# A change to a kernel

A Trainium2 kernel in raw Bass. Each change is traced through the code before it is run; then its result is given, and at the end why.

## The inputs

From the reference program:

~~~python
D_MODEL = 1024
BATCH = 1
SEQ = 256
DEPTH = 2
EPS = 1e-6
CONV_WIDTH = 4
LRU_WIDTH = D_MODEL // 2
LRU_BLOCKS = 8
LRU_BLOCK = LRU_WIDTH // LRU_BLOCKS
LRU_C = 8.0
ATT_HEAD_DIM = 64
ATT_Q_HEADS = (D_MODEL // 2) // ATT_HEAD_DIM
ATT_KV_HEADS = 2
ATT_GROUPS = ATT_Q_HEADS // ATT_KV_HEADS
ATT_Q_WIDTH = ATT_Q_HEADS * ATT_HEAD_DIM
ATT_KV_WIDTH = ATT_KV_HEADS * ATT_HEAD_DIM
WINDOW = 128
ROPE_THETA = 10000.0
EVEN_IN_COLS = 2 * LRU_WIDTH + ATT_Q_WIDTH + 2 * ATT_KV_WIDTH
EVEN_MIX_WIDTH = LRU_WIDTH + ATT_Q_WIDTH
D_FF_DENSE = 2816
GDN_HEADS = 8
GDN_HEAD_DIM = 128
GDN_WIDTH = GDN_HEADS * GDN_HEAD_DIM
GDN_CHUNK = 64
ODD_IN_COLS = 4 * GDN_WIDTH + 2 * GDN_HEADS
N_EXPERTS = 8
TOP_K = 2
D_FF_EXPERT = 3584
N_EVEN = (DEPTH + 1) // 2
N_ODD = DEPTH // 2
HEAD_DIM = 64
N_HEADS = D_MODEL // HEAD_DIM
HEADS_A = (N_HEADS * 3) // 8
HEADS_B = N_HEADS // 4
HEADS_C = N_HEADS - HEADS_A - HEADS_B
D_A = HEADS_A * HEAD_DIM
D_B = HEADS_B * HEAD_DIM
CONV_A_WIDTH = 31
def setup_inputs(seed=0):
    out = dict(first_inputs(seed))
    for name, value in second_inputs(seed + 1).items():
        if name != "x":
            out[name + "_2"] = value
    return out
def setup_inputs(seed=0):
    import zlib
    import numpy as np
    out = dict(_drawn_inputs(seed))
    spreads = {}
    factors = {'e_k_norm': 7.249}
    for name, (base, spread) in spreads.items():
        noise = np.random.default_rng([zlib.crc32(name.encode()), seed]).standard_normal(out[name].shape)
        drawn = base * np.exp(spread * noise) if base else spread * noise
        out[name] = jnp.asarray(drawn.astype(out[name].dtype))
    for name, factor in factors.items():
        out[name] = (out[name] * factor).astype(out[name].dtype)
    return out
~~~

## The kernel

This version passes the check below. Parts that the changes do not touch are left out, as marked.

~~~python
from contextlib import ExitStack
import numpy as np
import concourse.bass as bass
from concourse import mybir
F32 = mybir.dt.float32
F32R = mybir.dt.float32r
I32 = mybir.dt.int32
ALU = mybir.AluOpType
ACT = mybir.ActivationFunctionType
AX = mybir.AxisListType
P = 128
SEQ, D = 256, 1024
NT = SEQ // P
KT = D // P
HALF = 512
EPS = 1e-6
LN_EPS = 1e-5
LRU = 512
LT = LRU // P
CONV = 4
HQ, HKV, DH = 8, 2, 64
HK = HQ + HKV
LRU_C = 8.0
NEG = -1e30
DFF = 2816
FU = 256
NU = DFF // FU
PIECE = KT * FU
GH = 8
NLEV = 7
NE, FE = 8, 3584
FC = 512
NC = FE // FC
DA, DB, DC = 384, 256, 384
AT = DA // P
TAPS_A, TAPS_C = 31, 3
HB = 4
LAYERS2 = 2
def columns(items):
    at, where = 0, {}
    for name, width in items:
        where[name] = (at, at + width)
        at += width
    return where, at
CONST_COLS, CONST_W = columns([
# ... lines 46 to 48 left out
SMALL_COLS, SMALL_W = columns([
# ... lines 50 to 60 left out
class Signals(dict):
    def __init__(self, nc, ctx):
        super().__init__()
        self.nc, self.ctx = nc, ctx
    def __missing__(self, name):
        self[name] = self.ctx.enter_context(self.nc.semaphore(name))
        return self[name]
def bc(ap, axis, n):
    ap = ap.unsqueeze(axis)
    shape = list(ap.shape)
    shape[axis] = n
    return ap.to_broadcast(shape)
class Place:
    pass
def place(nc, ctx, w):
    m = Place()
    def sb(name, width, dt=F32):
        return ctx.enter_context(nc.sbuf_tensor(name, [P, width], dt))
    def cut(t, at, *dims):
        n = 1
        for d in dims:
            n *= d
        ap = t[:, at:at + n]
        if len(dims) == 2:
            return ap.rearrange("p (a b) -> p a b", b=dims[1])
        if len(dims) == 3:
            return ap.rearrange("p (a b c) -> p a b c", b=dims[1], c=dims[2])
        return ap
    m.w = w
    m.sig = Signals(nc, ctx)
    m.ps = [ctx.enter_context(nc.psum_tensor(f"bank{i}", [P, HALF], F32)) for i in range(8)]
    m.mslot = [sb(f"mslot{i}", KT * HALF) for i in range(4)]
# ... lines 93 to 108 left out
    R = 23600
    with nc.sbuf_tensor("scratch", [P, R], F32) as scratch:
# ... lines 111 to 119 left out
def split_product(pe, out, stationary, moving, start, stop):
    pe.matmul(out, stationary[0], moving[0], start=start, stop=False)
    pe.matmul(out, stationary[0], moving[1], start=False, stop=False)
    return pe.matmul(out, stationary[1], moving[0], start=False, stop=stop)
def mix_blocks(w):
    def cols(t, a, b):
        return t[:, a:b].rearrange("(k p) n -> p k n", p=P), b - a
# ... lines 127 to 138 left out
B_EVEN, B_ODD, B_SECOND = 0, 6, 16
def mblock(m, i):
    width = m.blocks[i][1]
    return m.mslot[i % 4][:, 0:KT * width].rearrange("p (k n) -> p k n", n=width)
def load_block(sp, m, i):
    if i >= 4:
        block_used(sp, m, i - 4)
    if i >= B_SECOND and i < B_SECOND + 4:
        sp.wait_ge(m.sig["r_end"], 1)
    sp.dma_start(mblock(m, i), m.blocks[i][0]).then_inc(m.sig[f"m_in{i % 4}"], 16)
def block_used(eng, m, i):
    eng.wait_ge(m.sig[f"m_used{i % 4}"], i // 4 + 1)
def block_in(pe, m, i):
    pe.wait_ge(m.sig[f"m_in{i % 4}"], 16 * (i // 4 + 1))
def ffn_piece(kind, u):
    if isinstance(u, int) and u == 0 and kind != "down":
        return {"gate": 0, "up": 1}[kind]
    if isinstance(u, int) and u == NU - 1 and kind == "down":
        return 3 * NU - 1
    return 3 * u + {"gate": -1, "down": 3, "up": 1}[kind]
KINDS = {"gate": 0, "up": 1, "down": 2}
def ffn_load(sp, m, v, w_gate, w_up, w_down, between):
    s = m.sig
    g = w_gate.rearrange("(k p) f -> p k f", p=P)
    up = w_up.rearrange("(k p) f -> p k f", p=P)
    dn = w_down.rearrange("(k p) n -> p k n", p=P)
    inner = lambda i: m.fslot[i].rearrange("p (k f) -> p k f", k=KT)
    def free(kind, u):
        if isinstance(u, int) and u == 0:
            if v > 0:
                sp.wait_ge(s["f_lo"], 3 * NU * (v - 1) + ffn_piece(kind, NU - 1) + 1)
        elif isinstance(u, int):
            sp.wait_ge(s["f_lo"], 3 * NU * v + ffn_piece(kind, u - 1) + 1)
        elif kind == "down":
            sp.wait_ge(s["f_lo"], 3 * NU * v + 3 * u + 1)
        else:
            sp.wait_ge(s["f_lo"], 3 * NU * v + 3 * u - {"gate": 3, "up": 1}[kind])
    def gate_up(u):
        free("gate", u)
        sp.dma_start(inner(0), g[:, :, bass.ds(u * FU, FU)]).then_inc(s["f_gin"], 16)
        free("up", u)
        sp.dma_start(inner(1), up[:, :, bass.ds(u * FU, FU)]).then_inc(s["f_uin"], 16)
    def down(u):
        free("down", u)
        sp.dma_start(m.fslot[2].rearrange("p (k n) -> p k n", n=D),
                     dn[:, bass.ds(u * (FU // P), FU // P), :]).then_inc(s["f_din"], 16)
# ... lines 185 to 269 left out
def out_pe(pe, m, i, yT):
    s = m.sig
    for half in range(2):
        block_in(pe, m, i + half)
        for t in range(NT):
            for k in range(KT):
                last = pe.matmul(m.ps[4 + 2 * t + half][:, :], yT[:, k, t * P:(t + 1) * P],
                                 mblock(m, i + half)[:, k, :], start=(k == 0), stop=(k == KT - 1))
            if t == NT - 1:
                last.then_inc(s[f"m_used{(i + half) % 4}"], 1)
            else:
                last.then_inc(s["o_done"], 1)
def out_dve(dve, m, i, n, scale=1.0):
    s = m.sig
    for half in range(2):
        for t in range(NT):
            if t == NT - 1:
                block_used(dve, m, i + half)
            else:
                dve.wait_ge(s["o_done"], 2 * n + half + 1)
            r = m.res[:, t, half * HALF:(half + 1) * HALF]
            last = dve.tensor_tensor(r, m.ps[4 + 2 * t + half][:, :], r, ALU.add)
    last.then_inc(s["res_ready"], 1)
def ffn_pe(pe, m, v):
    s, at = m.sig, v * NU
    def parts(kind, n):
        i = KINDS[kind]
        return [t[i][:, :].rearrange("p (k n) -> p k n", n=n) for t in (m.whi, m.wlo)]
    def split_in(kind, u):
        pe.wait_ge(s["f_lo"], 3 * at + ffn_piece(kind, u) + 1)
    def inner(kind, bank, done):
        hi, lo = parts(kind, FU)
        for j in range(FU // P):
            cols = slice(j * P, (j + 1) * P)
            for k in range(KT):
                last = split_product(pe, m.ps[bank][:, j * SEQ:(j + 1) * SEQ], (hi[:, k, cols], lo[:, k, cols]),
                                     (m.xh[:, k, :], m.xl[:, k, :]), start=(k == 0), stop=(k == KT - 1))
        last.then_inc(s[done], 1)
    def gate(u):
        split_in("gate", u)
        if not (v == 0 and isinstance(u, int) and u == 0):
            pe.wait_ge(s["f_silu"], u + at)
        inner("gate", 0, "f_gdone")
    def up(u):
        split_in("up", u)
        if not (v == 0 and isinstance(u, int) and u == 0):
            pe.wait_ge(s["f_h"], u + at)
        inner("up", 1, "f_udone")
    def down(u, first=False, final=False):
        split_in("down", NU - 1 if final else u)
        pe.wait_ge(s["f_h"], u + at + 1)
        hi, lo = parts("down", D)
        hh, hl = (t[:, :].rearrange("p (k t) -> p k t", t=SEQ) for t in (m.hh, m.hl))
        for k in range(FU // P):
            for t in range(NT):
                for half in range(2):
                    cols, tok = slice(half * HALF, (half + 1) * HALF), slice(t * P, (t + 1) * P)
                    last = split_product(pe, m.ps[4 + 2 * t + half][:, :], (hh[:, k, tok], hl[:, k, tok]),
                                         (hi[:, k, cols], lo[:, k, cols]),
                                         start=first and k == 0, stop=final and k == FU // P - 1)
        last.then_inc(s["f_ddone"], 1)
# ... lines 331 to 333 left out
    down(0, first=True)
# ... lines 335 to 340 left out
def ffn_parts_free(eng, m, v, kind, u):
    if not (v == 0 and isinstance(u, int) and u == 0):
        eng.wait_ge(m.sig[f"f_{kind[0]}done"], u + v * NU)
def ffn_hi(act, m, v, kind, u):
    i, at = KINDS[kind], v * NU
    act.wait_ge(m.sig[f"f_{kind[0]}in"], (u + at) * 16 + 16)
    ffn_parts_free(act, m, v, kind, u)
    act.activation(m.whi[i][:, :], m.fslot[i], ACT.Copy).then_inc(m.sig["f_hi"], 1)
def ffn_lo(dve, m, v, kind, u):
    i, at = KINDS[kind], v * NU
    dve.wait_ge(m.sig["f_hi"], 3 * at + ffn_piece(kind, u) + 1)
    ffn_parts_free(dve, m, v, kind, u)
    dve.tensor_tensor(m.wlo[i][:, :], m.fslot[i], m.whi[i][:, :], ALU.subtract).then_inc(m.sig["f_lo"], 1)
def ffn_act(act, m, v):
    s, at = m.sig, v * NU
    silu = ffn_silu(m)
    def one(u):
        act.wait_ge(s["f_gdone"], u + at + 1)
        if not (v == 0 and isinstance(u, int) and u == 0):
            act.wait_ge(s["f_h"], u + at)
        act.activation(silu, m.ps[0][:, :], ACT.Silu).then_inc(s["f_silu"], 1)
    one(0)
    ffn_hi(act, m, v, "gate", 1)
# ... lines 364 to 372 left out
def ffn_silu(m):
    return m.xT.rearrange("p k t -> p (k t)")[:, 0:HALF]
def ffn_dve(dve, m, v, scale):
    s, at = m.sig, v * NU
    silu, h = ffn_silu(m), m.xT.rearrange("p k t -> p (k t)")[:, HALF:2 * HALF]
    def hidden(u):
        dve.wait_ge(s["f_udone"], u + at + 1)
        dve.wait_ge(s["f_silu"], u + at + 1)
        dve.tensor_tensor(h, m.ps[1][:, :], silu, ALU.mult)
        dve.drain()
        if not (v == 0 and isinstance(u, int) and u == 0):
            dve.wait_ge(s["f_ddone"], u + at)
        dve.tensor_copy(m.hh[:, :], h)
        dve.drain()
        dve.tensor_tensor(m.hl[:, :], h, m.hh[:, :], ALU.subtract).then_inc(s["f_h"], 1)
# ... lines 388 to 400 left out
        for half in range(2):
# ... lines 402 to 404 left out
def softplus_head(dve, x, neg, mag):
    dve.tensor_scalar(neg, x, -1.0, None, ALU.mult)
    dve.drain()
    return dve.tensor_tensor(mag, x, neg, ALU.max)
# ... lines 409 to 428 left out
def steps(names):
    value, seen = {}, []
    for i, name in enumerate(names.split()):
        seen.append(name)
        value[name, seen.count(name)] = i + 1
    return value
E_DVE = steps("lamabs xc ms qk L kTd pev pev nm u2 ylru pn pTd pTd pTd od")
E_ACT = steps("lamexp gl gl sd rs rs rs rs rs rs rs rs qTa qTa a th beta exp pTa pTa pTa oa")
# ... lines 437 to 460 left out
    for i, bank in ((0, 0), (1, 2)):
# ... lines 462 to 478 left out
    for bank, name, done in ((0, "w_a", "e_r"), (2, "w_i", "e_i")):
# ... lines 480 to 492 left out
    def score(n, h, bank, at):
        rows = slice((h % 2) * DH, (h % 2 + 1) * DH)
        return pe.matmul(m.ps[bank][:, at:at + (n + 1) * P], e.qT[rows, h // 2, n * P:(n + 1) * P],
                         e.kT[rows, h // (HQ // HKV), 0:(n + 1) * P], start=True, stop=True)
# ... lines 497 to 541 left out
    for bank, out, bias, wait in ((0, e.rg, "b_a", "e_r"), (2, e.gi, "b_i", "e_i")):
# ... lines 543 to 563 left out
    for i, bank in ((1, 4), (3, 6), (5, 0)):
# ... lines 565 to 580 left out
    raw = [m.ps[j // 2][:, (j % 2) * SEQ:(j % 2 + 1) * SEQ] for j in range(LT)]
# ... lines 582 to 634 left out
    for half in range(2):
# ... lines 636 to 669 left out
    for i, bank in ((2, 5), (4, 7), (6, 1)):
# ... lines 671 to 681 left out
    o.K, o.BK, o.Q, o.QD, o.BGK, o.BV, o.KD, o.knT, o.bkT, o.qnT, o.qdT, o.dec, o.gb, o.TT, o.S = buf[:15]
# ... lines 683 to 691 left out
def heads4(bank):
    return bank[:, :].rearrange("p (h e) -> p h e", h=4)
def odd_pe(pe, m):
# ... lines 695 to 701 left out
    for b in range(6):
# ... lines 703 to 712 left out
        if b == 2:
            pe.wait_ge(s["d_g"], 1)
            pe.matmul(m.ps[1][:, 0:16], c["upto"], o.v["g"], start=True, stop=True)
            pe.matmul(m.ps[1][:, 16:32], c["ones"], o.v["g"], start=True, stop=True).then_inc(s["d_G"], 1)
    pe.wait_ge(s["d_Gs"], 1)
    for half in range(2):
# ... lines 719 to 739 left out
        for part, bank in ((0, 4), (1, 6), (2, 0)):
# ... lines 741 to 749 left out
        for src, bank in back:
# ... lines 751 to 755 left out
        for rhs, bank in ((o.bkT, 4), (o.qnT, 6)):
# ... lines 757 to 841 left out
def odd_norm_act(act, m, o, t):
    act.wait_ge(m.sig["d_oss"], t + 1)
    th = slice(t * GH, (t + 1) * GH)
    act.activation(o.v["osd"][:, th], o.v["oss"][:, th], ACT.Sqrt).then_inc(m.sig["d_osd"], 1)
# ... lines 846 to 857 left out
    for half in range(2):
        block_used(act, m, B_ODD + 6 + half)
    for half in range(2):
# ... lines 861 to 875 left out
        for i, (out, bank) in enumerate(((o.knT, 4), (o.qnT, 0))):
# ... lines 877 to 912 left out
def odd_dve(dve, m):
    s, o, c = m.sig, odd_mem(m), m.c
    v = o.v
    def th(name, t):
        return v[name][:, t * GH:(t + 1) * GH]
# ... lines 918 to 931 left out
    for b in range(6):
        block_used(dve, m, B_ODD + b)
        raw = [m.ps[2 + 2 * (b % 2) + j // 2][:, (j % 2) * SEQ:(j % 2 + 1) * SEQ] for j in range(4)]
        w = [m.s["oconv_w"][:, (4 * b + j) * CONV:(4 * b + j + 1) * CONV] for j in range(4)]
        for j in range(4):
            dve.tensor_scalar(o.qkvT[:, 4 * b + j, :], raw[j], w[j][:, CONV - 1:CONV], None, ALU.mult)
        for lag in range(1, CONV):
            dve.drain()
            for j in range(4):
                x = o.qkvT[:, 4 * b + j, lag:SEQ]
                dve.scalar_tensor_tensor(x, raw[j][:, 0:SEQ - lag], w[j][:, CONV - 1 - lag:CONV - lag], x,
                                         ALU.mult, ALU.add)
        dve.drain().then_inc(s["d_conv"], 1)
# ... lines 945 to 950 left out
    for t in range(NT):
# ... lines 952 to 990 left out
        dve.wait_ge(s["d_dec"], t + 1)
        for i, (out, bank) in enumerate(((o.LT, 4), (o.AT, 6))):
            dve.wait_ge(s["d_kk"], 2 * t + i + 1)
            if t == 1 and i == 0:
# ... lines 995 to 1015 left out
        if t == 0:
            dve.wait_ge(s["d_U"], 1)
            dve.tensor_copy(o.gb, bc(th("g", 1), 2, P)).then_inc(s["d_gb"], 1)
            dve.wait_ge(s["d_Ua"], 1)
        else:
            dve.wait_ge(s["d_WS"], 1)
            dve.wait_ge(s["d_Ua"], 2)
# ... lines 1023 to 1040 left out
    dve.tensor_tensor(x, x, bc(m.s["out_gain"], 1, GH), ALU.mult)
    dve.drain()
    dve.tensor_tensor(x, x, o.sg[:, t, :].rearrange("p (h e) -> p h e", h=GH), ALU.mult)
    dve.wait_ge(s["d_osd"], t + 1)
    dve.reciprocal(o.v["orr"][:, th], o.v["osd"][:, th])
    dve.drain()
    dve.tensor_tensor(x, x, bc(o.v["orr"][:, th], 2, P), ALU.mult).then_inc(s["d_on"], 1)
STEPS = 2 * NE + 1
PAIRS = 3 * NC
PE_AHEAD, LO_AHEAD = 3, 8
def moe_pair(kind, c):
    def place_of(c):
        if kind == "down":
            return PAIRS - 1 if isinstance(c, int) and c == NC - 1 else 3 * c + 4
        if isinstance(c, int) and c == 0:
            return 0 if kind == "gate" else 1
        return 3 * c - 1 if kind == "gate" else 3 * c
    first = 2 * place_of(c if isinstance(c, int) else 1) % 3
    return place_of(c), (first, (first + 1) % 3)
def moe_done(q, kind, c):
    return 2 * (q * PAIRS + moe_pair(kind, c)[0]) + 2 + PE_AHEAD
def moe_mem(m):
    r = Place()
    flat = lambda t: t.rearrange("p k t -> p (k t)")
    r.xgh, r.xgl = (flat(t)[:, 0:KT * P].rearrange("p (k t) -> p k t", k=KT) for t in (m.xh, m.xl))
    free_1, free_2 = 6 * PIECE + KT * P, 6 * PIECE + KT * SEQ + KT * P
    r.y = m.scr(free_1, D)
    r.oh = m.scr(free_2, NT, P)
    r.ohg = m.scr(free_2 + 256, NT, P)
    r.ohT = m.scr(free_2 + 512, SEQ)
    r.silu, r.h = flat(m.xT)[:, 0:FC], flat(m.xT)[:, FC:2 * FC]
    r.hh, r.hl = (t[:, :].rearrange("p (j t) -> p j t", j=FC // P) for t in (m.hh, m.hl))
    r.wg, r.wu = (m.mslot[i].rearrange("p (k n) -> p k n", k=KT) for i in range(2))
    r.wd = [m.mslot[2 + i].rearrange("p (k n) -> p k n", k=FC // P) for i in range(2)]
    at = [0]
    def tiny(n):
        at[0] += n
        return m.tiny(at[0] - n, n)
    te = lambda ap: ap.rearrange("p (t e) -> p t e", t=NT)
    r.lg, r.eq, r.sel1, r.sel2, r.sel, r.lg2, r.gate, r.rk1 = (te(tiny(NT * NE)) for _ in range(8))
    r.m1, r.m2, r.best, r.ex, r.w1, r.w2 = (tiny(NT) for _ in range(6))
    r.most, r.over = tiny(1), tiny(1)
    r.rank = te(tiny(NT * STEPS))
    r.gates = te(tiny(NT * STEPS))
    return r
def moe_load(sp, m):
    s, r, w = m.sig, moe_mem(m), m.w
    wg = w["o_moe_w_gate"][0].rearrange("e (k p) f -> e p k f", p=P)
    wu = w["o_moe_w_up"][0].rearrange("e (k p) f -> e p k f", p=P)
    wd = w["o_moe_w_down"][0].rearrange("e (k p) n -> e p k n", p=P)
    def free(q, pair):
        sp.wait_ge(s["r_lo"], 2 * (q * PAIRS + pair) + 2 + LO_AHEAD)
    def gate_up(q, e, c, gate_before, up_before):
        free(q, gate_before)
        sp.dma_start(r.wg, wg[bass.ds(e, 1), :, :, bass.ds(c * FC, FC)].rearrange("e p k f -> p (e k) f")).then_inc(s["r_gin"], 16)
        free(q, up_before)
        sp.dma_start(r.wu, wu[bass.ds(e, 1), :, :, bass.ds(c * FC, FC)].rearrange("e p k f -> p (e k) f")).then_inc(s["r_uin"], 16)
    def down(q, e, c, slot, before):
        free(q, before)
        sp.dma_start(r.wd[slot], wd[bass.ds(e, 1), :, bass.ds(c * (FC // P), FC // P), :]
                     .rearrange("e p k n -> p (e k) n")).then_inc(s[f"r_din{slot}"], 16)
    def later(q, e, c, slot):
        gate_up(q, e, c, 3 * (c - 1) - 1, 3 * (c - 1))
        down(q, e, c, slot, 3 * (c - 2) + 4)
    def expert(q, e):
        gate_up(q, e, 0, 3 * (NC - 1) - 1 - PAIRS, 3 * (NC - 1) - PAIRS)
        down(q, e, 0, 0, -1)
        gate_up(q, e, 1, 0, 1)
        down(q, e, 1, 1, -2)
        with sp.Fori(1, 3) as j:
            later(q, e, 2 * j, 0)
            later(q, e, 2 * j + 1, 1)
        later(q, e, NC - 1, 0)
    sp.wait_ge(s["r_q"], 1)
    rounds = sp.value_load(m.q_int[0:1, 1:2], min_val=1, max_val=2)
    with sp.Fori(0, rounds) as n:
        with sp.Fori(0, NE) as e:
            expert(n * NE + e, e)
def moe_steps(eng, m):
    eng.wait_ge(m.sig["r_q"], 1)
    return eng.value_load(m.q_int[0:1, 0:1], min_val=NE, max_val=2 * NE)
def moe_pe(pe, m):
    s, r, c = m.sig, moe_mem(m), m.c
    router = m.s["router"].rearrange("p (k e) -> p k e", k=KT)
    for t in range(NT):
        for k in range(KT):
            last = pe.matmul(m.ps[0][:, t * NE:(t + 1) * NE], m.xT[:, k, t * P:(t + 1) * P], router[:, k, :],
                             start=(k == 0), stop=(k == KT - 1))
    last.then_inc(s["r_lg"], 1)
    pe.wait_ge(s["r_sel"], 1)
    pe.matmul(m.ps[1][:, 0:NE], c["before"], r.sel[:, 0, :], start=True, stop=True)
    pe.matmul(m.ps[1][:, NE:2 * NE], c["ones"], r.sel[:, 0, :], start=True, stop=False)
    pe.matmul(m.ps[1][:, NE:2 * NE], c["before"], r.sel[:, 1, :], start=False, stop=True)
    pe.matmul(m.ps[1][:, 16:24], c["ones"], r.sel[:, 0, :], start=True, stop=False)
    pe.matmul(m.ps[1][:, 16:24], c["ones"], r.sel[:, 1, :], start=False, stop=True).then_inc(s["r_rank"], 1)
    pe.drain().then_inc(s["r_used"], PE_AHEAD)
    steps = moe_steps(pe, m)
    def gather(n):
        pe.wait_ge(s["r_oh"], n + 1)
        for k in range(KT):
            for t in range(NT):
                last = pe.matmul(m.ps[k // 4][:, (k % 4) * P:(k % 4 + 1) * P], m.xn[:, t, k * P:(k + 1) * P],
                                 r.oh[:, t, :], start=(t == 0), stop=(t == NT - 1))
        last.then_inc(s["r_gath"], 1)
    def pieces(q, kind, c, k):
        pair, places = moe_pair(kind, c)
        for half in range(2):
            n = 2 * (q * PAIRS + pair) + half
            pe.wait_ge(s["r_lo"], n + 1 + LO_AHEAD)
            yield half, [t[places[half]][:, :].rearrange("p (k n) -> p k n", k=k) for t in (m.whi, m.wlo)]
    def inner(q, bank, kind, c):
        for half, (hi, lo) in pieces(q, kind, c, KT // 2):
            for j in range(KT // 2):
                k = half * KT // 2 + j
                last = split_product(pe, m.ps[bank][:, :], (r.xgh[:, k, :], r.xgl[:, k, :]),
                                     (hi[:, j, :], lo[:, j, :]), start=(k == 0), stop=(k == KT - 1))
            last.then_inc(s["r_used"], 1)
    def turn(i):
        pe.wait_ge(s["r_h"], i + 2)
        for j in range(FC // P):
            last = pe.transpose(m.ps[2][:, j * P:(j + 1) * P], r.h[:, j * P:(j + 1) * P], c["ident"])
        last.then_inc(s["r_hT"], 1)
    def down(q, ch, first=False, final=False):
        pe.wait_ge(s["r_hTd"], q * NC + ch + 1)
        for half, (hi, lo) in pieces(q, "down", ch, FC // P // 2):
            for j in range(FC // P // 2):
                k = half * FC // P // 2 + j
                for side in range(2):
                    cols = slice(side * HALF, (side + 1) * HALF)
                    last = split_product(pe, m.ps[3 + side][:, :], (r.hh[:, k, :], r.hl[:, k, :]),
                                         (hi[:, j, cols], lo[:, j, cols]),
                                         start=first and k == 0, stop=final and k == FC // P - 1)
            last.then_inc(s["r_used"], 1)
    def chunk(q, ch, first=False):
        pe.wait_ge(s["r_silu"], q * NC + ch)
        inner(q, 0, "gate", ch)
        turn(q * NC + ch - 1)
        inner(q, 1, "up", ch)
        down(q, ch - 1, first=first)
    gather(0)
    with pe.Fori(0, steps) as q:
        pe.wait_ge(s["r_xgd"], q + 1)
        inner(q, 0, "gate", 0)
        inner(q, 1, "up", 0)
        pe.wait_ge(s["r_add"], q + 1)
        for t in range(NT):
            last = pe.transpose(m.ps[7][:, t * P:(t + 1) * P], r.ohg[:, t, :], c["ident"])
        last.then_inc(s["r_ohT"], 1)
        chunk(q, 1, first=True)
        with pe.Fori(2, NC) as ch:
            chunk(q, ch)
        turn(q * NC + NC - 1)
        down(q, NC - 1, final=True)
        gather(q + 1)
        pe.wait_ge(s["r_ohTa"], q + 1)
        pe.wait_ge(s["r_ya"], q + 1)
        pe.wait_ge(s["r_yd"], q + 1)
        for t in range(NT):
            for half in range(2):
                pe.matmul(m.ps[(5, 6, 7, 2)[2 * t + half]][:, :], r.ohT[:, t * P:(t + 1) * P],
                          r.y[:, half * HALF:(half + 1) * HALF], start=True, stop=True).then_inc(s["r_scat"], 1)
    pe.drain().then_inc(s["r_end"], 1)
def moe_act(act, m):
    s, r = m.sig, moe_mem(m)
    act.wait_ge(s["r_e"], 1)
    act.activation(r.ex, r.ex, ACT.Exp).then_inc(s["r_ed"], 1)
    steps = moe_steps(act, m)
    def gathered(n):
        act.wait_ge(s["r_gath"], n + 1)
        for k in range(KT):
            last = act.activation(r.xgh[:, k, :], m.ps[k // 4][:, (k % 4) * P:(k % 4 + 1) * P], ACT.Copy,
                                  scale=m.s["g3"][:, k:k + 1])
            if k % 4 == 3:
                last.then_inc(s["r_xga"], 1)
    def hi(q, kind, c, raw, arrived, chunks):
        pair, places = moe_pair(kind, c)
        act.wait_ge(s[arrived], chunks * 16)
        for half in range(2):
            act.wait_ge(s["r_used"], 2 * (q * PAIRS + pair) + half - 2 + PE_AHEAD)
            act.activation(m.whi[places[half]][:, :], raw[:, half * PIECE:(half + 1) * PIECE],
                           ACT.Copy).then_inc(s["r_hi"], 1)
    def gate_up(q, c):
        hi(q, "gate", c, m.mslot[0], "r_gin", q * NC + c + 1)
        hi(q, "up", c, m.mslot[1], "r_uin", q * NC + c + 1)
    def silu(q, c):
        act.wait_ge(s["r_used"], moe_done(q, "gate", c))
        act.wait_ge(s["r_h"], q * NC + c + 1)
        act.activation(r.silu, m.ps[0][:, :], ACT.Silu).then_inc(s["r_silu"], 1)
    def chunk(q, c, slot, chunks):
        gate_up(q, c)
        silu(q, c)
        hi(q, "down", c - 1, m.mslot[2 + slot], f"r_din{slot}", chunks)
    gathered(0)
    with act.Fori(0, steps) as q:
        gate_up(q, 0)
        silu(q, 0)
        act.wait_ge(s["r_ohT"], q + 1)
        act.activation(r.ohT, m.ps[7][:, 0:SEQ], ACT.Copy).then_inc(s["r_ohTa"], 1)
        chunk(q, 1, 0, q * 4 + 1)
        chunk(q, 2, 1, q * 3 + 1)
        with act.Fori(1, 3) as j:
            chunk(q, 2 * j + 1, 0, q * 4 + j + 1)
            chunk(q, 2 * j + 2, 1, q * 3 + j + 1)
        hi(q, "down", NC - 1, m.mslot[2], "r_din0", q * 4 + 4)
        act.wait_ge(s["r_used"], moe_done(q, "down", NC - 1))
        act.activation(r.y[:, 0:HALF], m.ps[3][:, :], ACT.Copy).then_inc(s["r_ya"], 1)
        gathered(q + 1)
def moe_dve(dve, m):
    s, r, c = m.sig, moe_mem(m), m.c
    dve.wait_ge(s["r_lg"], 1)
    dve.tensor_copy(r.lg, m.ps[0][:, 0:NT * NE].rearrange("p (t e) -> p t e", t=NT))
    dve.drain()
    def first_best(x, best, sel):
        dve.tensor_reduce(best, x, AX.X, ALU.max)
        dve.drain()
        dve.tensor_tensor(r.eq, x, bc(best, 2, NE), ALU.is_equal)
        dve.drain()
        dve.tensor_tensor(r.eq, r.eq, bc(c["eight"], 1, NT), ALU.mult)
        dve.drain()
        dve.tensor_reduce(r.best, r.eq, AX.X, ALU.max)
        dve.drain()
        dve.tensor_tensor(sel, r.eq, bc(r.best, 2, NE), ALU.is_equal)
        dve.drain()
    first_best(r.lg, r.m1, r.sel1)
# ... lines 1265 to 1274 left out
    dve.tensor_tensor(r.w2, r.ex, r.w1, ALU.mult)
    dve.tensor_tensor(r.sel1, r.sel1, bc(r.w1, 2, NE), ALU.mult)
    dve.drain()
    dve.tensor_tensor(r.sel2, r.sel2, bc(r.w2, 2, NE), ALU.mult)
    dve.drain()
    dve.tensor_tensor(r.gate, r.sel1, r.sel2, ALU.add)
    dve.wait_ge(s["r_rank"], 1)
    dve.scalar_tensor_tensor(r.rk1, m.ps[1][:, 0:NT * NE].rearrange("p (t e) -> p t e", t=NT), 1.0, r.sel,
                             ALU.add, ALU.mult)
    dve.tensor_reduce(r.most, m.ps[1][:, 16:24], AX.X, ALU.max)
    dve.drain()
    for n in range(2):
        cols = slice(n * NE, (n + 1) * NE)
        dve.tensor_scalar(r.rank[:, :, cols], r.rk1, -1.0 - n * P, None, ALU.add)
        dve.tensor_copy(r.gates[:, :, cols], r.gate)
    dve.memset(r.rank[:, :, STEPS - 1:STEPS], -1.0)
    dve.memset(r.gates[:, :, STEPS - 1:STEPS], 0.0)
    dve.tensor_scalar(r.over, r.most, float(P), None, ALU.is_gt)
    dve.drain()
    dve.tensor_scalar(m.q_int[:, 0:1], r.over, float(NE), float(NE), ALU.mult, ALU.add)
    dve.tensor_scalar(m.q_int[:, 1:2], r.over, 1.0, None, ALU.add)
    dve.drain().then_inc(s["r_q"], 1)
    dve.drain().then_inc(s["r_h"], 1)
    dve.drain().then_inc(s["r_add"], 1)
    dve.drain().then_inc(s["r_lo"], LO_AHEAD)
    def one_hot(n):
        for t in range(NT):
            rank, gate = r.rank[:, t, bass.ds(n, 1)], r.gates[:, t, bass.ds(n, 1)]
            dve.tensor_scalar(r.oh[:, t, :], c["iota"], rank, None, ALU.is_equal)
            dve.tensor_scalar(r.ohg[:, t, :], c["iota"], rank, gate, ALU.is_equal, ALU.mult)
        dve.drain().then_inc(s["r_oh"], 1)
    def gathered(n):
        for k in range(KT):
            dve.wait_ge(s["r_xga"], 2 * n + k // 4 + 1)
            last = dve.scalar_tensor_tensor(r.xgl[:, k, :], m.ps[k // 4][:, (k % 4) * P:(k % 4 + 1) * P],
                                            m.s["g3"][:, k:k + 1], r.xgh[:, k, :], ALU.mult, ALU.subtract)
        last.then_inc(s["r_xgd"], 1)
    def lo(q, kind, c, raw):
        pair, places = moe_pair(kind, c)
        for half in range(2):
            dve.wait_ge(s["r_hi"], 2 * (q * PAIRS + pair) + half + 1)
            dve.tensor_tensor(m.wlo[places[half]][:, :], raw[:, half * PIECE:(half + 1) * PIECE],
                              m.whi[places[half]][:, :], ALU.subtract).then_inc(s["r_lo"], 1)
    def gate_up(q, c):
        lo(q, "gate", c, m.mslot[0])
        lo(q, "up", c, m.mslot[1])
    def hidden(q, c):
        dve.wait_ge(s["r_used"], moe_done(q, "up", c))
        dve.wait_ge(s["r_silu"], q * NC + c + 1)
        dve.tensor_tensor(r.h, r.silu, m.ps[1][:, :], ALU.mult).then_inc(s["r_h"], 1)
    def turned(i):
        dve.wait_ge(s["r_hT"], i + 1)
        turned_h = m.ps[2][:, :].rearrange("p (j t) -> p j t", j=FC // P)
        dve.tensor_copy(r.hh, turned_h)
        dve.drain()
        dve.tensor_tensor(r.hl, turned_h, r.hh, ALU.subtract).then_inc(s["r_hTd"], 1)
    def chunk(q, c, slot):
        gate_up(q, c)
        turned(q * NC + c - 1)
        lo(q, "down", c - 1, m.mslot[2 + slot])
        hidden(q, c)
    steps = moe_steps(dve, m)
    one_hot(0)
    gathered(0)
    with dve.Fori(0, steps) as q:
        gate_up(q, 0)
        hidden(q, 0)
        chunk(q, 1, 0)
        chunk(q, 2, 1)
        with dve.Fori(1, 3) as j:
            chunk(q, 2 * j + 1, 0)
            chunk(q, 2 * j + 2, 1)
        dve.wait_ge(s["r_ohT"], q + 1)
        one_hot(q + 1)
        turned(q * NC + NC - 1)
        lo(q, "down", NC - 1, m.mslot[2])
        dve.wait_ge(s["r_used"], moe_done(q, "down", NC - 1))
        dve.tensor_copy(r.y[:, HALF:D], m.ps[4][:, :]).then_inc(s["r_yd"], 1)
        gathered(q + 1)
        for t in range(NT):
            for half in range(2):
                dve.wait_ge(s["r_scat"], q * 4 + 2 * t + half + 1)
                x = m.res[:, t, half * HALF:(half + 1) * HALF]
                last = dve.tensor_tensor(x, x, m.ps[(5, 6, 7, 2)[2 * t + half]][:, :], ALU.add)
        last.then_inc(s["r_add"], 1)
    dve.drain().then_inc(s["res_ready"], 1)
PAD_A, PAD_C = TAPS_A - 1, TAPS_C - 1
def second_mem(m):
# ... lines 1363 to 1379 left out
def two_banks(m, bank, x, i):
    if i == 0:
        return m.ps[bank][:, :].rearrange("p (a t) -> p a t", a=2), x[:, 0:2, :]
    return m.ps[bank + 1][:, 0:SEQ], x[:, 2, :]
def second_pe(pe, m, l):
    s, c, base = m.sig, second_mem(m), B_SECOND + 8 * l
    def project(j, bank):
        block_in(pe, m, base + j)
        for a in range(AT):
            for k in range(KT):
                last = pe.matmul(m.ps[bank + a // 2][:, (a % 2) * SEQ:(a % 2 + 1) * SEQ],
                                 mblock(m, base + j)[:, k, a * P:(a + 1) * P], m.xT[:, k, :],
                                 start=(k == 0), stop=(k == KT - 1))
        last.then_inc(s[f"m_used{j % 4}"], 1)
# ... lines 1394 to 1406 left out
    for t in range(NT):
        for h in range(HB):
            at = t * DB + h * 64
            last = pe.matmul(m.ps[4][:, at:at + 64], c.ws[:, h, :], c.v[:, t, h * 64:(h + 1) * 64],
                             start=True, stop=True)
    last.then_inc(s["c_s"], 1)
    pe.wait_ge(s["c_yb"], l + 1)
# ... lines 1414 to 1433 left out
def second_act(act, m, l):
    s, c, base, p = m.sig, second_mem(m), B_SECOND + 8 * l, m.s2[l]
    block_used(act, m, base + 1)
    for i in range(2):
        src, dst = two_banks(m, 2, c.sg, i)
        last = act.activation(dst, src, ACT.Sigmoid)
    last.then_inc(s["c_sg"], 1)
    block_used(act, m, base + 2)
    for t in range(NT):
        last = act.activation(c.g[:, t, :], m.ps[4 + t][:, :], ACT.Gelu_apprx_tanh)
    last.then_inc(s["c_gb"], 1)
    for j, bank, out in ((3, 6, c.cbs), (4, 0, c.ccs), (5, 2, c.cxs)):
        block_used(act, m, base + j)
        for i in range(2):
            src, dst = two_banks(m, bank, out, i)
# ... lines 1449 to 1464 left out
def second_dve(dve, m, l):
    s, c, base, p = m.sig, second_mem(m), B_SECOND + 8 * l, m.s2[l]
    dve.memset(c.apad[:, :, 0:PAD_A], 0.0)
    dve.tensor_tensor(c.ws, p["w_s"].rearrange("p (h t) -> p h t", h=HB), bc(m.c["upto"], 1, HB), ALU.mult)
    block_used(dve, m, base)
    dve.wait_ge(s["c_sg"], l + 1)
    for i in range(2):
        src, sg = two_banks(m, 0, c.sg, i)
        dst = c.apad[:, 0:2, PAD_A:] if i == 0 else c.apad[:, 2, PAD_A:]
        dve.tensor_tensor(dst, src, sg, ALU.mult)
    dve.drain().then_inc(s["c_apad"], 1)
    w = p["conv_a_w"].rearrange("p (a i) -> p a i", a=AT)
    for i in range(TAPS_A):
        for a in range(AT):
            x = c.apad[:, a, i:i + SEQ]
            if i == 0:
                dve.tensor_scalar(c.acc[:, a, :], x, w[:, a, 0:1], p["conv_a_b"][:, a:a + 1], ALU.mult, ALU.add)
            else:
                dve.scalar_tensor_tensor(c.acc[:, a, :], x, w[:, a, i:i + 1], c.acc[:, a, :], ALU.mult, ALU.add)
        dve.drain()
# ... lines 1485 to 1512 left out
def second_gate_norm(dve, m, c, l, p):
    dve.wait_ge(m.sig["c_gb"], l + 1)
    for t in range(NT):
        dve.bn_stats(c.st[t], c.g[:, t, DB:2 * DB])
    dve.drain()
    for t in range(NT):
        dve.bn_aggr(c.mv[t], c.st[t])
    dve.drain()
    for t in range(NT):
        dve.tensor_scalar(c.var[:, t:t + 1], c.mv[t][:, 1:2], LN_EPS, None, ALU.add)
    dve.drain().then_inc(m.sig["c_ms"], 1)
def second_gate_scale(dve, m, c, l, p):
    dve.wait_ge(m.sig["c_sd"], 2 * l + 1)
    dve.reciprocal(c.r[:, 0:2], c.sd[:, 0:2])
    dve.drain()
    for t in range(NT):
        dve.tensor_scalar(c.v[:, t, :], c.g[:, t, DB:2 * DB], c.mv[t][:, 0:1], c.r[:, t:t + 1],
                          ALU.subtract, ALU.mult)
    dve.drain()
    dve.tensor_tensor(c.v, c.v, bc(p["ln_v_g"], 1, NT), ALU.mult)
    dve.drain()
    dve.tensor_tensor(c.v, c.v, bc(p["ln_v_b"], 1, NT), ALU.add).then_inc(m.sig["c_vl"], 1)
# ... lines 1535 to 1549 left out
NAMES = [
# ... lines 1551 to 1554 left out
STAGES = 99
def start_hi(act, m, v):
    ffn_hi(act, m, v, "gate", 0)
    ffn_hi(act, m, v, "up", 0)
def start_lo(dve, m, v):
    ffn_lo(dve, m, v, "gate", 0)
    ffn_lo(dve, m, v, "up", 0)
def build(nc, w, out):
    with ExitStack() as ctx:
# ... lines 1564 to 1569 left out
        def _(sp):
# ... lines 1571 to 1579 left out
                def ahead():
                    for i in range(B_ODD, B_ODD + 4):
                        load_block(sp, m, i)
# ... lines 1583 to 1588 left out
            if STAGES >= 5:
                for l in range(LAYERS2):
                    first = B_SECOND + 8 * l
                    def ahead(first=first):
                        for i in range(first, first + 4):
                            load_block(sp, m, i)
# ... lines 1595 to 1680 left out
        def _(pool):
            if STAGES >= 3:
                odd_pool(pool, m)
            if STAGES >= 5:
                for l in range(LAYERS2):
                    second_pool(pool, m, l)
def final_gain(m):
    return m.xT.rearrange("p k t -> p (k t)")[:, 0:D]
# ... lines 1689 to 1691 left out
    half = DH // 2
# ... lines 1693 to 1712 left out
def by_partition(a):
    a = a.reshape(-1, a.shape[-1] // P, P)
    return a.transpose(2, 1, 0).reshape(P, -1)
def rows(a, times=1):
    a = np.tile(a.reshape(1, -1), (1, times))
    return np.broadcast_to(a, (P, a.shape[1]))
def block_diagonal(a):
    out = np.zeros((P, LT, P), a.dtype)
    for h in range(a.shape[0]):
        r = slice((h % 2) * 64, (h % 2 + 1) * 64)
        out[r, h // 2, r] = a[h]
    return out.reshape(P, LT * P)
def kernel(**inputs):
# ... lines 1726 to 1762 left out
    w = {n: nc.dram_tensor(f"in_{n}", v.shape, F32, kind="ExternalInput").ap() for n, v in arrays.items()}
    out = nc.dram_tensor("out_x", (1, SEQ, D), F32, kind="ExternalOutput").ap()
# ... lines 1765 to 1768 left out
~~~

## The check

Each version is built for the chip and then run in the instruction-level simulator with its race detector on. The run must end, and the outputs must be finite and agree with the reference within bounds. A version can fail by a data race, a semaphore race, a deadlock, NaN or inf, wrong values, a read of memory that it has not written, or a refusal by the build. The simulator fills memory that was never written with NaN and refuses most reads of bytes that still belong to an earlier tile.

## Change 1, to the kernel above

~~~diff
--- before.py
+++ after.py
@@ -1047,7 +1047,7 @@
     dve.tensor_tensor(x, x, bc(o.v["orr"][:, th], 2, P), ALU.mult).then_inc(s["d_on"], 1)
 STEPS = 2 * NE + 1
 PAIRS = 3 * NC
-PE_AHEAD, LO_AHEAD = 3, 8
+PE_AHEAD = 3
 def moe_pair(kind, c):
     def place_of(c):
         if kind == "down":
@@ -1089,33 +1089,52 @@
     wu = w["o_moe_w_up"][0].rearrange("e (k p) f -> e p k f", p=P)
     wd = w["o_moe_w_down"][0].rearrange("e (k p) n -> e p k n", p=P)
     def free(q, pair):
-        sp.wait_ge(s["r_lo"], 2 * (q * PAIRS + pair) + 2 + LO_AHEAD)
-    def gate_up(q, e, c, gate_before, up_before):
-        free(q, gate_before)
+        sp.wait_ge(s["r_lo"], 2 * (q * PAIRS + pair) + 2)
+    def gate(e, c):
         sp.dma_start(r.wg, wg[bass.ds(e, 1), :, :, bass.ds(c * FC, FC)].rearrange("e p k f -> p (e k) f")).then_inc(s["r_gin"], 16)
-        free(q, up_before)
+    def up(e, c):
         sp.dma_start(r.wu, wu[bass.ds(e, 1), :, :, bass.ds(c * FC, FC)].rearrange("e p k f -> p (e k) f")).then_inc(s["r_uin"], 16)
-    def down(q, e, c, slot, before):
-        free(q, before)
+    def down(e, c, slot):
         sp.dma_start(r.wd[slot], wd[bass.ds(e, 1), :, bass.ds(c * (FC // P), FC // P), :]
                      .rearrange("e p k n -> p (e k) n")).then_inc(s[f"r_din{slot}"], 16)
+    def gate_up(q, e, c):
+        free(q, 3 * (c - 1) - 1 if not isinstance(c, int) or c > 1 else 0)
+        gate(e, c)
+        free(q, 3 * (c - 1) if not isinstance(c, int) or c > 1 else 1)
+        up(e, c)
     def later(q, e, c, slot):
-        gate_up(q, e, c, 3 * (c - 1) - 1, 3 * (c - 1))
-        down(q, e, c, slot, 3 * (c - 2) + 4)
-    def expert(q, e):
-        gate_up(q, e, 0, 3 * (NC - 1) - 1 - PAIRS, 3 * (NC - 1) - PAIRS)
-        down(q, e, 0, 0, -1)
-        gate_up(q, e, 1, 0, 1)
-        down(q, e, 1, 1, -2)
+        gate_up(q, e, c)
+        free(q, 3 * (c - 2) + 4)
+        down(e, c, slot)
+    def rest(q, e):
+        gate_up(q, e, 1)
         with sp.Fori(1, 3) as j:
             later(q, e, 2 * j, 0)
             later(q, e, 2 * j + 1, 1)
         later(q, e, NC - 1, 0)
+    def first(before, e):
+        free(before, 3 * (NC - 1) - 1)
+        gate(e, 0)
+        free(before, 3 * (NC - 1))
+        up(e, 0)
+        free(before, PAIRS - 1)
+        down(e, 0, 0)
+        down(e, 1, 1)
+    for i, load in enumerate((lambda: gate(0, 0), lambda: up(0, 0), lambda: down(0, 0, 0), lambda: down(0, 1, 1))):
+        block_used(sp, m, B_SECOND - 4 + i)
+        load()
     sp.wait_ge(s["r_q"], 1)
     rounds = sp.value_load(m.q_int[0:1, 1:2], min_val=1, max_val=2)
-    with sp.Fori(0, rounds) as n:
-        with sp.Fori(0, NE) as e:
-            expert(n * NE + e, e)
+    with sp.Fori(1, rounds + 1) as n:
+        with sp.Fori(0, NE - 1) as e:
+            q = (n - 1) * NE + e
+            rest(q, e)
+            first(q, e + 1)
+        rest(n * NE - 1, NE - 1)
+        first(n * NE - 1, 0)
+    sp.wait_ge(s["r_uin"], 16 * (rounds * (NE * NC) + 1))
+    sp.wait_ge(s["r_din0"], 16 * (rounds * (NE * 4) + 1))
+    sp.wait_ge(s["r_din1"], 16 * (rounds * (NE * 3) + 1))
 def moe_steps(eng, m):
     eng.wait_ge(m.sig["r_q"], 1)
     return eng.value_load(m.q_int[0:1, 0:1], min_val=NE, max_val=2 * NE)
@@ -1142,14 +1161,14 @@
                 last = pe.matmul(m.ps[k // 4][:, (k % 4) * P:(k % 4 + 1) * P], m.xn[:, t, k * P:(k + 1) * P],
                                  r.oh[:, t, :], start=(t == 0), stop=(t == NT - 1))
         last.then_inc(s["r_gath"], 1)
-    def pieces(q, kind, c, k):
+    def pieces(q, kind, c, k, halves=(0, 1)):
         pair, places = moe_pair(kind, c)
-        for half in range(2):
+        for half in halves:
             n = 2 * (q * PAIRS + pair) + half
-            pe.wait_ge(s["r_lo"], n + 1 + LO_AHEAD)
+            pe.wait_ge(s["r_lo"], n + 1)
             yield half, [t[places[half]][:, :].rearrange("p (k n) -> p k n", k=k) for t in (m.whi, m.wlo)]
-    def inner(q, bank, kind, c):
-        for half, (hi, lo) in pieces(q, kind, c, KT // 2):
+    def inner(q, bank, kind, c, halves=(0, 1)):
+        for half, (hi, lo) in pieces(q, kind, c, KT // 2, halves):
             for j in range(KT // 2):
                 k = half * KT // 2 + j
                 last = split_product(pe, m.ps[bank][:, :], (r.xgh[:, k, :], r.xgl[:, k, :]),
@@ -1177,10 +1196,15 @@
         turn(q * NC + ch - 1)
         inner(q, 1, "up", ch)
         down(q, ch - 1, first=first)
+    def bring_back():
+        for t in range(NT):
+            for half in range(2):
+                pe.matmul(m.ps[(5, 6, 7, 2)[2 * t + half]][:, :], r.ohT[:, t * P:(t + 1) * P],
+                          r.y[:, half * HALF:(half + 1) * HALF], start=True, stop=True).then_inc(s["r_scat"], 1)
     gather(0)
+    pe.wait_ge(s["r_xgd"], 1)
+    inner(0, 0, "gate", 0)
     with pe.Fori(0, steps) as q:
-        pe.wait_ge(s["r_xgd"], q + 1)
-        inner(q, 0, "gate", 0)
         inner(q, 1, "up", 0)
         pe.wait_ge(s["r_add"], q + 1)
         for t in range(NT):
@@ -1189,16 +1213,17 @@
         chunk(q, 1, first=True)
         with pe.Fori(2, NC) as ch:
             chunk(q, ch)
+        pe.wait_ge(s["r_silu"], q * NC + NC)
         turn(q * NC + NC - 1)
+        gather(q + 1)
         down(q, NC - 1, final=True)
-        gather(q + 1)
+        pe.wait_ge(s["r_xgd"], q + 2)
+        inner(q + 1, 0, "gate", 0, halves=(0,))
         pe.wait_ge(s["r_ohTa"], q + 1)
         pe.wait_ge(s["r_ya"], q + 1)
         pe.wait_ge(s["r_yd"], q + 1)
-        for t in range(NT):
-            for half in range(2):
-                pe.matmul(m.ps[(5, 6, 7, 2)[2 * t + half]][:, :], r.ohT[:, t * P:(t + 1) * P],
-                          r.y[:, half * HALF:(half + 1) * HALF], start=True, stop=True).then_inc(s["r_scat"], 1)
+        bring_back()
+        inner(q + 1, 0, "gate", 0, halves=(1,))
     pe.drain().then_inc(s["r_end"], 1)
 def moe_act(act, m):
     s, r = m.sig, moe_mem(m)
@@ -1212,39 +1237,47 @@
                                   scale=m.s["g3"][:, k:k + 1])
             if k % 4 == 3:
                 last.then_inc(s["r_xga"], 1)
-    def hi(q, kind, c, raw, arrived, chunks):
+    def hi(q, kind, c, raw, arrived, chunks, halves=(0, 1)):
         pair, places = moe_pair(kind, c)
         act.wait_ge(s[arrived], chunks * 16)
-        for half in range(2):
+        for half in halves:
             act.wait_ge(s["r_used"], 2 * (q * PAIRS + pair) + half - 2 + PE_AHEAD)
             act.activation(m.whi[places[half]][:, :], raw[:, half * PIECE:(half + 1) * PIECE],
                            ACT.Copy).then_inc(s["r_hi"], 1)
-    def gate_up(q, c):
-        hi(q, "gate", c, m.mslot[0], "r_gin", q * NC + c + 1)
+    def gate(q, c, halves=(0, 1)):
+        hi(q, "gate", c, m.mslot[0], "r_gin", q * NC + c + 1, halves)
+    def up(q, c):
         hi(q, "up", c, m.mslot[1], "r_uin", q * NC + c + 1)
     def silu(q, c):
         act.wait_ge(s["r_used"], moe_done(q, "gate", c))
         act.wait_ge(s["r_h"], q * NC + c + 1)
         act.activation(r.silu, m.ps[0][:, :], ACT.Silu).then_inc(s["r_silu"], 1)
     def chunk(q, c, slot, chunks):
-        gate_up(q, c)
+        gate(q, c)
+        up(q, c)
         silu(q, c)
         hi(q, "down", c - 1, m.mslot[2 + slot], f"r_din{slot}", chunks)
     gathered(0)
+    gate(0, 0)
     with act.Fori(0, steps) as q:
-        gate_up(q, 0)
+        up(q, 0)
         silu(q, 0)
+        gate(q, 1)
         act.wait_ge(s["r_ohT"], q + 1)
         act.activation(r.ohT, m.ps[7][:, 0:SEQ], ACT.Copy).then_inc(s["r_ohTa"], 1)
-        chunk(q, 1, 0, q * 4 + 1)
+        up(q, 1)
+        silu(q, 1)
+        hi(q, "down", 0, m.mslot[2], "r_din0", q * 4 + 1)
         chunk(q, 2, 1, q * 3 + 1)
         with act.Fori(1, 3) as j:
             chunk(q, 2 * j + 1, 0, q * 4 + j + 1)
             chunk(q, 2 * j + 2, 1, q * 3 + j + 1)
         hi(q, "down", NC - 1, m.mslot[2], "r_din0", q * 4 + 4)
+        gate(q + 1, 0, halves=(0,))
+        gathered(q + 1)
+        gate(q + 1, 0, halves=(1,))
         act.wait_ge(s["r_used"], moe_done(q, "down", NC - 1))
         act.activation(r.y[:, 0:HALF], m.ps[3][:, :], ACT.Copy).then_inc(s["r_ya"], 1)
-        gathered(q + 1)
 def moe_dve(dve, m):
     s, r, c = m.sig, moe_mem(m), m.c
     dve.wait_ge(s["r_lg"], 1)
@@ -1296,7 +1329,6 @@
     dve.drain().then_inc(s["r_q"], 1)
     dve.drain().then_inc(s["r_h"], 1)
     dve.drain().then_inc(s["r_add"], 1)
-    dve.drain().then_inc(s["r_lo"], LO_AHEAD)
     def one_hot(n):
         for t in range(NT):
             rank, gate = r.rank[:, t, bass.ds(n, 1)], r.gates[:, t, bass.ds(n, 1)]
@@ -1309,15 +1341,12 @@
             last = dve.scalar_tensor_tensor(r.xgl[:, k, :], m.ps[k // 4][:, (k % 4) * P:(k % 4 + 1) * P],
                                             m.s["g3"][:, k:k + 1], r.xgh[:, k, :], ALU.mult, ALU.subtract)
         last.then_inc(s["r_xgd"], 1)
-    def lo(q, kind, c, raw):
+    def lo(q, kind, c, raw, halves=(0, 1)):
         pair, places = moe_pair(kind, c)
-        for half in range(2):
+        for half in halves:
             dve.wait_ge(s["r_hi"], 2 * (q * PAIRS + pair) + half + 1)
             dve.tensor_tensor(m.wlo[places[half]][:, :], raw[:, half * PIECE:(half + 1) * PIECE],
                               m.whi[places[half]][:, :], ALU.subtract).then_inc(s["r_lo"], 1)
-    def gate_up(q, c):
-        lo(q, "gate", c, m.mslot[0])
-        lo(q, "up", c, m.mslot[1])
     def hidden(q, c):
         dve.wait_ge(s["r_used"], moe_done(q, "up", c))
         dve.wait_ge(s["r_silu"], q * NC + c + 1)
@@ -1329,28 +1358,32 @@
         dve.drain()
         dve.tensor_tensor(r.hl, turned_h, r.hh, ALU.subtract).then_inc(s["r_hTd"], 1)
     def chunk(q, c, slot):
-        gate_up(q, c)
+        lo(q, "gate", c, m.mslot[0])
+        lo(q, "up", c, m.mslot[1])
         turned(q * NC + c - 1)
         lo(q, "down", c - 1, m.mslot[2 + slot])
         hidden(q, c)
     steps = moe_steps(dve, m)
     one_hot(0)
     gathered(0)
+    lo(0, "gate", 0, m.mslot[0])
     with dve.Fori(0, steps) as q:
-        gate_up(q, 0)
+        lo(q, "up", 0, m.mslot[1])
         hidden(q, 0)
         chunk(q, 1, 0)
+        dve.wait_ge(s["r_ohT"], q + 1)
+        one_hot(q + 1)
         chunk(q, 2, 1)
         with dve.Fori(1, 3) as j:
             chunk(q, 2 * j + 1, 0)
             chunk(q, 2 * j + 2, 1)
-        dve.wait_ge(s["r_ohT"], q + 1)
-        one_hot(q + 1)
+        lo(q, "down", NC - 1, m.mslot[2])
         turned(q * NC + NC - 1)
-        lo(q, "down", NC - 1, m.mslot[2])
+        lo(q + 1, "gate", 0, m.mslot[0], halves=(0,))
+        gathered(q + 1)
+        lo(q + 1, "gate", 0, m.mslot[0], halves=(1,))
         dve.wait_ge(s["r_used"], moe_done(q, "down", NC - 1))
         dve.tensor_copy(r.y[:, HALF:D], m.ps[4][:, :]).then_inc(s["r_yd"], 1)
-        gathered(q + 1)
         for t in range(NT):
             for half in range(2):
                 dve.wait_ge(s["r_scat"], q * 4 + 2 * t + half + 1)
~~~

### Trace

1. The hunks in order:
 - Constants: `LO_AHEAD` goes.
 - `moe_load`: `r_lo` thresholds lose 8; first loads of `mslot[0..3]` wait on `m_used0..3`; the expert loop rotates, with one extra prefetch and final waits on `r_uin`, `r_din0`, `r_din1`.
 - `moe_pe`: `halves` added; gate 0 leaves the loop head; gather moves before the last down; next gate 0 is split around `bring_back` (banks 0, 5, 6, 7, 2).
 - `moe_act`: same rotation; `gate(q, 1)` precedes the `r_ohT` wait; `gathered(q + 1)` precedes the `r.y` copy.
 - `moe_dve`: the `r_lo` drain goes; `one_hot` moves up; last `lo`/`turned` swap; rotation.

2. Can the early loads overwrite live blocks? `block_used(sp, m, 12 + i)` waits for `m_used{i} >= 4`. Slot 0 holds blocks 0, 4, 8, 12; slot 2 holds 2, 6, 10, 14, so the fourth increment is the last odd block. `out_pe` increments on the last matmul of the half, and the Trainium skill (TensorE) states matmuls complete in program order. The slots are free by these waits, if the left-out projections of `odd_pe` increment in the same way. Any alias of `mslot` in `odd_mem` or `place` is left out.

3. SP thresholds. Pair order is gate0 0, up0 1, gate1 2, up1 3, down0 4, gate2 5, ..., gate6 17, up6 18, down5 19, down6 20.
 - `gate_up(q, e, 1)` waits for pairs 0 and 1, exactly its slots' former contents.
 - c = 2 waits for pairs 2 and 3, and its down for pair 4. c = 6 waits for 14, 15, and 16 (down4).
 - `first` waits for 17, 18, 20; pair 20 covers slot 0, and slot 1 ended at pair 19.
 Every overwrite follows the DVE `lo`, which itself waits for the ACT `hi`.

4. DMA counts. `r_gin` and `r_uin` have seven per expert, `r_din0` four, `r_din1` three. ACT asks `q*4+1`, `q*3+1`, then j = 1 asks `q*4+2` and `q*3+2`, and down6 asks `q*4+4`. Can two DMAs in flight share one semaphore? Each successor on a slot is issued only after that slot's `r_lo`, hence after 16 full increments. One round gives 56 + 1 up loads, 32 + 1 and 24 + 1 down loads, matching the final waits; the last gate load is awaited by ACT. Expert index: e + 1 reaches 7, then `first(..., 0)` reads expert 0, in bounds.

5. Round arithmetic: n = 1 gives q = 0..6, then `n*NE-1` = 7; n = 2 gives 8..14, then 15. Steps are 8 or 16, so both agree. Column q + 1 = 16 exists, since `STEPS` is 17. The removed `LO_AHEAD` had made negative pair waits legal; now the smallest `r_lo` wait is 2, with the increments starting at zero. No `r_lo` user retains the 8.

6. Piece slots. For piece n (42 per step, divisible by 3) ACT waits for `r_used >= n + 1`, meaning piece n - 3 is consumed, given the initial 3. PE order is 40, 41 (down6), 42 (gate half 0), 43 (half 1); ACT and DVE produce the same order. `places[half]` for pair 0 is (0, 1), equal to 42 % 3 and 43 % 3.

7. Does the step's end deadlock? ACT piece 40 needs 37, piece 41 needs 38 (down5 half 0), whose `lo` and `turned(5)` precede DVE's wait. DVE then runs `lo` down6 and `turned(6)`; PE's `turn` needs `r_h >= 7q+8`, given by `hidden(q,6)`. ACT piece 42 needs 39, available. `gather(q+1)` needs `r_oh >= q+2`, given after chunk 1. ACT piece 43 needs piece 40, used by down6 half 0, which needs `r_hTd >= 7q+7` and `r_lo` for piece 40, both already produced. PE half 0 needs `r_xgd >= q+2` and piece 42. ACT and DVE then reach `r_used` 42q+45 (piece 41) and raise `r_ya`, `r_yd`. No cycle.

8. Start of the next step: `up` pieces 2, 3 need pieces -1 and 0 of that step, consumed. `gate(q, 1)` pieces 4, 5 need 1 and 2; PE does 2 in up0 before its `r_add` wait. ACT therefore reaches `r_ohT` without circular dependence. `up(q,1)` needs pieces 3 and 4, and piece 4 waits only for `r_silu >= 7q+1` and `lo` gate1. Open.

9. PSUM. Gather overwrites banks 0 and 1: ACT's read of 0 is covered by `r_silu >= 7q+7`, DVE's of 1 by `turn`'s `r_h`. Gate half 0 overwrites bank 0 after `r_xgd`, which follows both engines' reads through `r_xga`. `start` is at k = 0 and `stop` at k = 7; `bring_back` between them uses banks 5, 6, 7, 2, so it clears no bank 0 bits. Bank 2 was read by `turned(6)`, covered by `r_hTd`; bank 7 by `r_ohTa`. Banks 5, 6, 7, 2 are awaited through `r_add` before the next transpose. Banks 3 and 4 restart after `r_ya`, `r_yd`.

10. SBUF. `one_hot(q+1)` overwrites `r.oh` after `gathered(q)`, which followed `r_gath`, and `r.ohg` after `r_ohT >= q+1`. `xgh` and `xgl` are rewritten after `r_gath >= q+2`, behind up6 in PE order. `r.y` and `r.ohT` of step q are read by `bring_back` before PE can raise the signals releasing their next writers. `hh`/`hl`: `turn(i)` stands after `down(i-1)` on PE.

11. Tail: the last gate 0 is computed for nobody. Its inputs are real: expert 0 weights, and a gathered block. `r_end` follows PE's waits for both halves' `r_lo`, so `mslot[0]` is no longer read; SP's final waits drain the others before `load_block`.

12. A further tail question: DVE raises `res_ready` after the last `r_scat`, while PE still reads `whi[1]`, `wlo[1]`, `xgh`, `xgl` in half 1. Formerly `r_scat` ended all PE reads. `second_dve` opens with `dve.memset(c.apad[:, :, 0:PAD_A], 0.0)` and the `c.ws` write with no wait of its own. If those bytes alias the split buffers, ordering depends on the norm in between. `second_mem`, `place` and `norm_dve` are left out. A norm evacuation on DVE that waits for PE transposes would sit behind half 1 in PE order and close it; the printed lines neither confirm nor refute that.

13. Weighing: loop counts, slots, banks and signals agree at the first, middle and last trips. The riskiest new access inside the loop is gate half 0 writing bank 0 next to the gathered reads, closed by `pe.wait_ge(s["r_xgd"], q + 2)`. The residual doubt is the unneeded tail product against the next layer's first scratch writes, a possible data race not established by the printed code. The forecast is a pass.

Verdict before the run: it passes the check (chance of passing: 76 in 100).

### Result

The version failed with a data race.

~~~text
RaceCondition: Single-core race (core 0)
WRITE(weights_hi1) without proper synchronization with prior op READ(weights_hi1) which is PE instruction #6874, but this WRITE is only synchronized with PE instructions through #6871.
Prior Instruction I-2844 :  PE Matmult out=[dt.float32@bank0_set:[[512, 128], [1, 512]]] in=[dt.float32r@weights_hi1_set:[[2048, 128], [1, 512]], dt.float32r@x_lo_set+512:[[2048, 128], [1, 128]]] start_tensor_calc=False stop_tensor_calc=False tile_size=(128, 128) tile_position=(0, 0) 
Current Instruction I-5661 : ACT Activation wait:S[f_udone]>=11 out=[dt.float32r@weights_hi1_set:[[2048, 128], [1, 2048]]] in=[dt.float32@scratch_set+19504:[[23600, 128], [1, 2048]], 0, 1, 0] func=ActivationFunctionType.Copy  update:S[f_hi]++1
~~~

## Trying a fix

Step 12 found it: the tail half 1 outlives the last `r_scat`. PE #6874 reads `weights_hi1` and `x_lo` at 512 (k = 4); ACT's `f_udone` >= 11 write is `ffn_hi` "up", v = 1, u = 0, synchronised through #6871. ACT and DVE need `r_end` before leaving.

~~~diff
--- before.py
+++ after.py
@@ -1279,4 +1279,5 @@
         act.wait_ge(s["r_used"], moe_done(q, "down", NC - 1))
         act.activation(r.y[:, 0:HALF], m.ps[3][:, :], ACT.Copy).then_inc(s["r_ya"], 1)
+    act.wait_ge(s["r_end"], 1)
 def moe_dve(dve, m):
     s, r, c = m.sig, moe_mem(m), m.c
@@ -1391,4 +1392,5 @@
                 last = dve.tensor_tensor(x, x, m.ps[(5, 6, 7, 2)[2 * t + half]][:, :], ALU.add)
         last.then_inc(s["r_add"], 1)
+    dve.wait_ge(s["r_end"], 1)
     dve.drain().then_inc(s["res_ready"], 1)
 PAD_A, PAD_C = TAPS_A - 1, TAPS_C - 1
~~~

`r_end` comes from a PE drain after half 1, so both engines follow every tail read of `whi[1]`, `wlo[1]`, `xgh` and `xgl`. No cycle arises: PE needs only `r_lo`, `r_ya` and `r_yd`, all raised before the new waits. No count changes. The residual risk is a second fault in the rotated loads or the left-out next layer, which the first race may have hidden; the traced loop makes that unlikely. Chance of passing: 87 in 100.

The patched version passed the check.

The run confirms the ordering; the patched version was not run on a chip. The ACT wait cures the race. The DVE wait adds order no run showed necessary: `ffn_lo` already waits for `f_hi`. It gives up overlap between half 1 and DVE's later work. "PE needs only" is false: PE also waits for other signals, among them `r_xgd` and `r_ohTa`, and these are raised before the new waits too. A wait in `start_hi`, for v = 1 only, would be another place.

## Why change 1 failed

The race report gives the rule: a write must be synchronised with the prior read. FFN 0's eleven "up" rounds had already met the writer's own wait, so it counted no MoE read. Before the change the four products that raise `r_scat`, which now stand in `bring_back`, followed every weight read on PE. On a chip the output would likely be the same (not run): no MoE instruction consumes the tail product, and the printed FFN gate and MoE gate groups on bank 0 restart with `start=(k == 0)`.

The trace in hindsight. Step 12 reached the right reader, but looked for a writer only in `second_dve`, through a possible alias, and let a norm perhaps close the gap. Step 13 kept that as a residual doubt and forecast a pass. The direct next writer, in the printed `start_hi` and `ffn_hi`, was never visited. Working out `eng.wait_ge(m.sig[f"f_{kind[0]}done"], u + v * NU)` for v = 1 would have shown that the writer's own wait orders nothing against the tail. ACT's last direct wait on PE in `moe_act` is for piece 41, and a chain through DVE's `r_scat` wait reaches no further than `bring_back`. That chain covers half 0 (piece 42), but not half 1 (piece 43). The reported read at `x_lo` + 512 is the third product of half 1, so #6871 lies just before that half. Where `start_hi` is called after the MoE, and what ACT waits for on the way, is left out. It is the report that shows that no other wait closed the gap.

Step 11 called the tail's result unneeded and checked `mslot[0]`, but not the split buffers. Step 5 is also wrong in a number: the smallest `r_lo` wait is 1, on PE for piece 0; 2 is SP's smallest.

Step 12's suspicion about `second_dve` is not shown by any run. The patched version does put a DVE wait before `res_ready`, which would close such an alias, but its pass does not show that the alias exists.

To carry over. When a software-pipelined loop gains an unused prefetch computation after its last iteration, take each buffer that this tail reads, find its next writer on every engine after the loop, and check that some wait (the writer's own, an earlier one on its engine or a chain through another engine), or an explicit drain where the writer is on the tail's own engine, orders the write after the tail's last read. A wait for a total already reached in an earlier phase does not.
